# A change to a kernel

A Trainium2 kernel in raw Bass. Each change is traced through the code before it is run; then its result is given, and at the end why.

## The inputs

From the reference program:

~~~python
D_MODEL = 1024
BATCH = 1
SEQ = 512
DEPTH = 1
DEC_BATCH = 8
DEC_SEQ = 8
PAST_LEN = 2048
PAGE_SIZE = 128
SSM_WIDTH = D_MODEL // 2
SSM_GROUP = 16
SSM_GROUPS = SSM_WIDTH // SSM_GROUP
SSM_STATE = 64
DT_MIN = 0.001
DT_MAX = 0.1
SWA_HEADS = 8
SWA_KV_HEADS = 2
SWA_REP = SWA_HEADS // SWA_KV_HEADS
SWA_HEAD_DIM = 64
SWA_WIDTH = SWA_HEADS * SWA_HEAD_DIM
SWA_KV_WIDTH = SWA_KV_HEADS * SWA_HEAD_DIM
WINDOW = 128
REL_BUCKETS = 32
REL_MAX_DIST = 128
MEM_TOKENS = 256
MEM_HEADS = 4
MEM_HEAD_DIM = 128
MEM_WIDTH = MEM_HEADS * MEM_HEAD_DIM
N_BRANCHES = 3
IN_SPLITS = (SSM_WIDTH, SWA_WIDTH, SWA_KV_WIDTH, SWA_KV_WIDTH, MEM_WIDTH)
IN_COLS = sum(IN_SPLITS) + N_BRANCHES * D_MODEL
N_EXPERT_GROUPS = 4
EXPERTS_PER_GROUP = 8
N_EXPERTS = N_EXPERT_GROUPS * EXPERTS_PER_GROUP
TOP_K_IN_GROUP = 2
D_EXPERT = D_MODEL // 4
EPS = 1e-6
NEG_INF = -1e30
kernel_name = 'hybrid_s5_swa_sink_memx_hmoe_step'
~~~

The reference program's inputs, by name, type and shape:

~~~text
x_prompt: float32 [1, 512, 1024]
x_sample: float32 [8, 8, 1024]
cache_swa_k: float32 [1, 8, 128, 2, 64]
cache_swa_v: float32 [1, 8, 128, 2, 64]
state_ssm_re: float32 [1, 8, 32, 64]
state_ssm_im: float32 [1, 8, 32, 64]
cache_mem_k: float32 [1, 8, 256, 4, 128]
cache_mem_v: float32 [1, 8, 256, 4, 128]
mem_prompt: float32 [1, 256, 1024]
norm1_g: float32 [1, 1024]
w_in: float32 [1, 1024, 4864]
lam_re: float32 [1, 32, 64]
lam_im: float32 [1, 32, 64]
log_dt: float32 [1, 32]
bm_re: float32 [1, 32, 64, 16]
bm_im: float32 [1, 32, 64, 16]
cm_re: float32 [1, 32, 16, 64]
cm_im: float32 [1, 32, 16, 64]
d_skip: float32 [1, 512]
w_glu: float32 [1, 512, 512]
b_glu: float32 [1, 512]
sinks: float32 [1, 8]
rel_table: float32 [32, 8]
mem_norm_g: float32 [1, 1024]
w_mem_kv: float32 [1, 1024, 1024]
w_br_ssm: float32 [1, 512, 1024]
w_br_swa: float32 [1, 512, 1024]
w_br_mem: float32 [1, 512, 1024]
w_out: float32 [1, 1024, 1024]
norm2_g: float32 [1, 1024]
w_rg: float32 [1, 1024, 4]
b_rg: float32 [1, 4]
w_rexp: float32 [1, 1024, 32]
b_rexp: float32 [1, 32]
w_e_gate: float32 [1, 32, 1024, 256]
w_e_up: float32 [1, 32, 1024, 256]
w_e_down: float32 [1, 32, 256, 1024]
final_norm_g: float32 [1024]
~~~

## The kernel

This version passes the check below. Parts that the changes do not touch are left out, as marked.

~~~python
from contextlib import ExitStack
import concourse.bass as bass
from concourse import mybir
F32 = mybir.dt.float32
F32R = mybir.dt.float32r
U32 = mybir.dt.uint32
I32 = mybir.dt.int32
ALU = mybir.AluOpType
ACT = mybir.ActivationFunctionType
AX = mybir.AxisListType.X
P = 128
D = 1024
KT = D // P
NP_, NB, NQ = 512, 8, 8
T = NP_ + NB * NQ
TT = 5
ROWS = [128, 128, 128, 128, 64]
WROWS, WTOK = [64, 128, 128, 128, 128], [512, 0, 128, 256, 384]
# ... lines 19 to 26 left out
NE, DE = 32, 256
# ... lines 28 to 30 left out
BLK = NE + OVER
NPAIR, NPAIR_ALL = NE // 2, BLK // 2
# ... lines 33 to 42 left out
O_Z = 17408
O_O = 19712
O_H = O_Z
# ... lines 46 to 49 left out
O_RS, O_EPS, O_KTS = 30784, 30800, 30816
O_ID = 31360
# ... lines 52 to 54 left out
O_A = 34368
WORDS = 53136
REGIONS = [(0, O_TH), (O_TH, O_Z), (O_Z, O_A), (O_A, WORDS)]
# ... lines 58 to 78 left out
A_WG = O_A
# ... lines 80 to 94 left out
M_THE, M_HID, M_HT, M_YO = 26624, 27136, 27648, 28160
# ... lines 96 to 101 left out
SLOTS_E += [O_A + 14336, O_A + 16384, O_X, O_X + 2048, O_TH]
NSLOT = len(SLOTS_E)
assert max(SLOTS_E) + 2048 <= WORDS and O_X + 4096 <= O_TH
def plan_chunks():
# ... lines 106 to 114 stand in the diff
N_MAIN = 6 * NPAIR
N_CONST = 436
_at = [M_R]
def _take(n):
# ... lines 119 to 125 left out
R_SIDE = R_TM + 192
R_SEL = [O_X + 4096 + 128 * t for t in range(4)] + [R_SIDE]
assert R_SIDE + 512 <= O_A
R_NB, R_RA, R_OB, R_FL, R_OV = _take(96), _take(10), _take(10), _take(10), _take(10)
# ... lines 130 to 135 stand in the diff
    jobs = [f"u{t}" for t in range(TT)] + ["rsb"] + [f"kv{t}" for t in range(TT)] + ["kT"]
    jobs += [f"q{m}" for m in range(4)] + [f"K{i}" for i in range(8)]
    jobs += [f"VT{i}" for i in range(4)] + [f"U{i}" for i in range(4)] + [f"B{i}" for i in range(4)]
    jobs += [f"g0{d}" for d in range(8)] + [f"qm{m}" for m in range(4)] + [f"Y{i}" for i in range(4)]
    jobs += [f"g{j}" for j in range(EARLY)]
    jobs += [f"Z{i}" for i in range(4)] + [f"mm{i}" for i in range(4)] + ["kmT"]
# ... lines 142 to 163 left out
FILL = [1, 1, 1, 1, 1, 1, 1, 1, 1, 1, 2, 2, 4, 4, 4, 4]
def pieces_at(step):
    first = sum(FILL[:step])
    return PIECES[first:first + FILL[step]] if step < len(FILL) else PIECES[first:]
# ... lines 168 to 185 left out
def build(nc, small, ssm, h0, xT, x, memT, mem, wstream, wexp, bias, sbias, skT, sv, mkT, mv, cache_k, cache_v,
# ... lines 187 to 192 left out
    def regions(name, dtype):
        tensors = []
        with ExitStack() as stack:
            for i, (start, end) in enumerate(REGIONS):
                tensors.append(stack.enter_context(nc.sbuf_tensor(f"{name}{i}", [P, end - start], dtype)))
        return tensors
    sb, sr = regions("sb", F32), regions("sr", F32R)
    with ExitStack() as ctx:
        def sem(name):
            return ctx.enter_context(nc.semaphore(name))
        ps = [ctx.enter_context(nc.psum_tensor(f"ps{i}", [P, 1024], F32)) for i in range(4)]
        def view(tensors, off, dims, p0=0, pn=P):
            i = next(i for i, (_, end) in enumerate(REGIONS) if off < end) if isinstance(off, int) else 3
            start, end = REGIONS[i]
            if isinstance(off, int):
                assert off + sum(s * (n - 1) for s, n in dims if s > 0) < end
            return bass.AP(tensors[i], (off - start) + p0 * (end - start), [[end - start, pn]] + [[s, n] for s, n in dims])
        def at(off, *dims, p0=0, pn=P):
            return view(sb, off, dims, p0, pn)
        def r32(off, n):
            return view(sr, off, ((1, n),))
        def pat(i, off, *dims, p0=0, pn=P):
            return bass.AP(ps[i], p0 * 1024 + off, [[1024, pn]] + [[s, n] for s, n in dims])
        ident = at(O_ID, (1, 128))
        ps_ready = sem("ps_ready")
        ps_free = [sem(f"ps_free{i}") for i in range(4)]
        vec_step, act_step = sem("vec_step"), sem("act_step")
        w_ready = [sem(f"w_ready{i}") for i in range(RING)]
        w_used = sem("w_used")
        ld = {n: sem("ld_" + n) for n in ("small", "ssm", "const", "h0", "memT", "mem", "bias", "samp", "svn", "uc", "T",
                                          "rows", "wr", "gf")}
        ld_x4 = sem("ld_x4")
        ld_xT = [sem(f"ld_xT{i}") for i in range(4)]
        ld_row = [sem(f"ld_row{t}") for t in range(TT)]
        x_sq, consts_set, gx_ready, xn_ready = sem("x_sq"), sem("consts_set"), sem("gx_ready"), sem("xn_ready")
        rs_ready, diag_ready = sem("rs_ready"), sem("diag_ready")
        u_sb, kv_sb, kT_sb, kts_sb, q_sb = (sem(n) for n in ("u_sb", "kv_sb", "kT_sb", "kts_sb", "q_sb"))
        u_out, kvs_out, kz_out = sem("u_out"), sem("kvs_out"), sem("kz_out")
        ssm_act, ang_ready, par_ready, ssm_built = sem("ssm_act"), sem("ang_ready"), sem("par_ready"), sem("ssm_built")
        ks_sb, vt_sb, ug_sb = sem("ks_sb"), sem("vt_sb"), sem("ug_sb")
        scan, scanned = sem("scan"), sem("scanned")
        yc_sb, gelu_in, gelu_th, zc_ready, z_sb = sem("yc_sb"), sem("gelu_in"), sem("gelu_th"), sem("zc_ready"), sem("z_sb")
        qm_sb, memn, memsq, mkv_sb, kmT_sb, thg_sb, zz_ready = (sem(n) for n in (
            "qm_sb", "memn", "memsq", "mkv_sb", "kmT_sb", "thg_sb", "zz_ready"))
        qz_ready, sel_ready = sem("qz_ready"), sem("sel_ready")
        stat_ready, exp_ready, p_ready, pt_ready, o_sb = (sem(n) for n in (
            "stat_ready", "exp_ready", "p_ready", "pt_ready", "o_sb"))
        ld_kv = [sem(f"ld_kv{i}") for i in range(4)]
        gate_sb, gate_used, h_ready = sem("gate_sb"), sem("gate_used"), sem("h_ready")
        ss2, rt_ready, x2_ready, x2T_sb, gate_d, gate_e, m_onehot, oh_ready, idx_ready = (
            sem(n) for n in ("ss2", "rt_ready", "x2_ready", "x2T_sb", "gate_d", "gate_e", "m_onehot", "oh_ready", "idx_ready"))
        oh2_ready, tb2_ps, over_step, side_ready, wr_ready, rs_last, x2_gain = (
            sem(n) for n in ("oh2_ready", "tb2_ps", "over_step", "side_ready", "wr_ready", "rs_last", "x2_gain"))
        hi_ready, lo_ready, sel0_ready = sem("hi_ready"), sem("lo_ready"), sem("sel0_ready")
        xg_clear = sem("xg_clear")
        t_ready, svn_ready, up_sb, root_ready = sem("t_ready"), sem("svn_ready"), sem("up_sb"), sem("root_ready")
        k_out = [sem(f"k_out{i}") for i in range(4)]
        x2_out = [sem(f"x2_out{i}") for i in range(2)]
        ew_ready = [sem(f"ew_ready{i}") for i in range(NSLOT)]
        ew_used = sem("ew_used")
        xg_ready = [sem(f"xg_ready{i}") for i in range(2)]
        y_sent = [sem(f"y_sent{i}") for i in range(2)]
# ... lines 255 to 261 stand in the diff
            return J[job] % 4
        def filled(eng, job):
            eng.wait_ge(ps_ready, J[job] + 1)
        def free_count(job):
# ... lines 266 to 274 left out
        class Chain:
            def __init__(self, eng, step):
                self.eng, self.step, self.count, self.last = eng, step, {}, None
            def do(self, ins, to=None, value=None):
                to = self.step if to is None else to
                ins.then_inc(to, 1)
                self.count[id(to)] = self.count.get(id(to), 0) + 1
                self.last = (to, self.count[id(to)] if value is None else value)
            def free(self, ins, job):
                self.do(ins, ps_free[pair(job)], free_count(job))
            def settle(self):
                self.eng.wait_ge(*self.last)
        @block.sync
        def _(sp):
            sp.dma_start(at(O_SM, (1, N_SMALL)), small).then_inc(ld["small"], 16)
            for s in range(RING):
# ... lines 291 to 293 left out
                if s == 1:
                    for t in range(TT):
                        R = ROWS[t]
                        sp.dma_start(at(A_XR[t], (1, D), pn=R), x[t * 128:t * 128 + R, :]).then_inc(ld_row[t], 16)
                    sp.dma_start(at(A_XR[4], (1, D), p0=64, pn=64), x[512:576, :]).then_inc(ld_row[4], 16)
# ... lines 299 to 338 left out
            sp.wait_ge(xt_ps, NPAIR)
            load_gain()
            with sp.If(overflow(sp) > 0):
                for n in range(N_MAIN, len(CHUNKS)):
                    j = 2 * (CHUNKS[n][1] - NPAIR) + CHUNKS[n][3]
# ... lines 344 to 348 left out
                for s in range(2):
                    sp.wait_ge(y_sent[s], 16 * (NPAIR_ALL // 2))
            for s in range(2):
                sp.wait_ge(y_sent[s], 16 * (NPAIR // 2))
            for t in range(TT):
                R = WROWS[t]
                for k in range(2):
                    sp.dma_start(at(A_WG + t * 2048 + k * D, (1, D), pn=R),
                                 y_d[k * T + WTOK[t]:k * T + WTOK[t] + R, :]).then_inc(ld_row[t], 16)
            for t in range(TT):
                R = WROWS[t]
                sp.wait_ge(y_done, t + 1)
                sp.dma_start(out_y[WTOK[t]:WTOK[t] + R, :], at(O_H + t * D, (1, D), pn=R)).then_inc(y_st, 16)
            sp.wait_ge(y_st, 16 * TT)
        @block.tensor
        def _(pe):
# ... lines 365 to 378 left out
            def mm(*a, **kw):
                return signed(nc.tensor.matmul(*a, **kw))
            def three(out, w_hi, w_lo, x_hi, x_lo, start, stop, n=TH):
                mm(out, r32(w_hi, 128), r32(x_hi, n), start=start, stop=False)
                mm(out, r32(w_hi, 128), r32(x_lo, n), start=False, stop=False)
                return mm(out, r32(w_lo, 128), r32(x_hi, n), start=False, stop=stop)
            def turn_tile(*a):
                return signed(nc.tensor.transpose(*a))
            def columns(job, w, wstep, src, kts):
                take(job)
                p = pair(job)
                for half in range(2):
                    for kt in range(kts):
                        if job == "q0" and half == 0:
                            pe.wait_ge(xn_ready, kt + 1)
                        last = mm(pat(p, half * 512, (1, TH)), at(w + kt * wstep, (1, 128)),
                                  at(src + kt * T + half * TH, (1, TH)), start=(kt == 0), stop=(kt == kts - 1))
                return last
            def rows_of(job, off, w, wn, n, src, t, kts=KT, wstep=None, srcw=T):
                wstep = wn if wstep is None else wstep
                R = ROWS[t]
                for kt in range(kts):
                    if job == "u0" and off == 0:
                        pe.wait_ge(gx_ready, kt + 1)
                    last = mm(pat(pair(job), off, (1, n), pn=R), at(src + kt * srcw + t * 128, (1, R)),
                              at(w + kt * wstep, (1, n)), start=(kt == 0), stop=(kt == kts - 1))
                return last
            def side_by_side(job, src, ws):
                for kt in range(KT):
                    for i, (w, n) in enumerate(ws):
                        last = mm(pat(pair(job), 0, (1, n), p0=64 * i, pn=64), at(src + kt * T + 512, (1, 64)),
# ... lines 410 to 429 left out
            for t in range(TT):
                R = ROWS[t]
                last = mm(pat(pair("rsb"), t * 128, (1, R)), at(O_ONE, (1, 128), pn=R), at(O_DG + t * 128, (1, R), pn=R),
# ... lines 433 to 648 left out
            def piece(name):
# ... lines 650 to 656 left out
                if kind == "g":
                    half = "ab".index(name[-1])
# ... lines 659 to 661 left out
                    for kt in range(KT):
                        wo, xo = (n % 2) * 128 + kt * 256, kt * T + half * TH
                        if is_late(name):
                            last = three(pat(pair(name), 0, (1, TH)), wh + wo, w + wo, A_XH + xo, O_X + xo, kt == 0, kt == KT - 1)
                        else:
                            last = mm(pat(pair(name), 0, (1, TH)), at(w + wo, (1, 128)), at(O_X + xo, (1, TH)),
# ... lines 668 to 672 left out
                else:
# ... lines 674 to 678 left out
                    for half in range(2):
                        for kt in range(4):
                            wo, xo = (n % 4) * 512 + kt * 128, kt * T + half * TH
                            last = three(pat(pair(name), half * 512, (1, TH)), wh + wo, w + wo,
# ... lines 683 to 708 left out
            def turn_norm(t):
                R = WROWS[t]
                pe.wait_ge(h_ready, 4 * (t + 1))
                take(f"x2T{t}")
                for kt in range(KT):
                    last = turn_tile(pat(pair(f"x2T{t}"), kt * 128, (1, R)),
                                     at(O_H + t * D + kt * 128, (1, 128), pn=R), at(O_ID, (1, R), pn=R))
                last.then_inc(ps_ready, 1)
            def logits(t):
                R = WROWS[t]
# ... lines 719 to 722 left out
                for kt in range(KT):
                    last = mm(pat(pair(f"lg{t}"), 0, (1, 40), pn=R), at(M_X2T + (t % 2) * 1024 + kt * 128, (1, R)),
                              at(M_WR + kt * 40, (1, 40)), start=(kt == 0), stop=(kt == KT - 1))
                last.then_inc(ps_ready, 1)
            def ranks(t):
                R = WROWS[t]
# ... lines 729 to 731 left out
                last = mm(dst, at(R_TRI, (1, R), pn=R), at(R_M + t * 32, (1, 32), pn=R), start=True, stop=(t == 0))
                if t:
                    last = mm(dst, at(O_ONE, (1, R)), at(R_MC + (t - 1) * 32, (1, 32)), start=False, stop=True)
                last.then_inc(ps_ready, 1)
            def table(t):
                R = WROWS[t]
                pe.wait_ge(oh_ready, t + 1)
                take(f"tb{t}")
                for x in range(2):
                    for k in range(2):
                        last = mm(pat(pair(f"tb{t}"), 0, (1, 2 * NPAIR), p0=RB * x, pn=RB),
                                  at(R_RH + (t % 2) * 128 + k * RB, (1, RB), pn=R),
                                  at(R_EV + (t % 2) * 128 + k * 32 + x, (64, 2), (2, NPAIR), pn=R),
# ... lines 745 to 770 left out
            def first_rows(t):
                R = WROWS[t]
# ... lines 773 to 775 left out
                for kt in range(KT):
                    last = mm(pat(pair("xs"), kt * 128, (1, 128)), at(O_H + t * D + kt * 128, (1, 128), pn=R),
# ... lines 778 to 791 left out
            mm(pat(pair("cnt"), 0, (1, 32)), at(O_ONE, (1, 128)), at(R_MC + (TT - 1) * 32, (1, 32)),
# ... lines 793 to 799 left out
            def turn_rows(i):
                pe.wait_ge(xg_ready[i % 2], 16 * ((i + 1) // 2))
                wait_pos(pe, xT_sb, i)
                for kt in range(KT):
                    last = turn_tile(pat(0, kt * 128, (1, 128)), at(M_XG + (i % 2) * 1024 + kt * 128, (1, 128)), ident)
                last.then_inc(xt_ps, 1)
            def gate_up(i, h):
# ... lines 807 to 809 left out
                w = [weights_of(("gu", i, h, x)) for x in range(2)]
                for kt in range(4 * h, 4 * h + 4):
                    for x in range(2):
                        last = mm(pat(1, (i % 2) * 512, (1, 512), p0=RB * x, pn=RB),
# ... lines 814 to 820 left out
            def turn_hidden(i):
                pe.wait_ge(hid_ready, i + 1)
                wait_pos(pe, hT_sb, i)
                for c in range(2):
                    last = turn_tile(pat(2, c * 128, (1, 128)), at(M_HID + (i % 2) * 256 + c * 128, (1, 128)), ident)
                last.then_inc(hT_ps, 1)
            def down(i):
                pe.wait_ge(hT_sb, i + 1)
                wait_pos(pe, y_copied, i)
                w = [weights_of(("d", i, 0, x)) for x in range(2)]
                for half in range(2):
                    for c in range(2):
                        for x in range(2):
                            last = mm(pat(3, half * 512, (1, 512), p0=RB * x, pn=RB),
                                      at(M_HT + (i % 2) * 256 + c * 128 + RB * x, (1, RB)),
# ... lines 836 to 852 stand in the diff
                pe.wait_ge(ps_free[i], last_job // 4 + 1)
            def pairs(i0, i1):
                if i0:
# ... lines 856 to 862 stand in the diff
                pe.wait_ge(oh2_ready, 1)
                for x in range(2):
                    for n in range(10):
                        R = WROWS[n % TT]
# ... lines 867 to 873 stand in the diff
            fn = nc.scalar.activation
            for i in range(4):
                act.dma_start(at(O_XG + i * 2 * T, (1, 2 * T)), xT[:, i * 2 * T:(i + 1) * 2 * T]).then_inc(ld_xT[i], 16)
            act.dma_start(at(O_TH, (1, 2048)), ssm).then_inc(ld["ssm"], 16)
# ... lines 878 to 884 left out
            for t in range(TT):
                R = ROWS[t]
                act.wait_ge(ld_row[t], 16 if t < TT - 1 else 32)
# ... lines 888 to 890 left out
            fn(at(O_RS, (1, TT)), at(O_RS, (1, TT)), ACT.Sqrt, scale=1.0 / D, bias=at(O_EPS, (1, 1))).then_inc(root_ready, 1)
            def copy_out(job, dst, src, to, **kw):
                filled(act, job)
                c.free(fn(dst, src, ACT.Copy, **kw), job)
                act.wait_ge(*c.last)
                act.sem_inc(to, 1)
            def copy_sides(job, dst, n, to):
                filled(act, job)
                for i in range(2):
                    ins = fn(at(dst + i * n, (1, n), pn=64), pat(pair(job), 0, (1, n), p0=64 * i, pn=64), ACT.Copy,
                             scale=at(O_RS + 4, (1, 1), p0=64 * i, pn=64))
# ... lines 902 to 905 left out
                act.sem_inc(to, 1)
            act.wait_ge(rs_ready, 1)
            for t in range(TT - 1):
                R = ROWS[t]
                copy_out(f"u{t}", at(A_US + t * 512, (1, 512), pn=R), pat(pair(f"u{t}"), 0, (1, 512), pn=R), u_sb,
                         scale=at(O_RS + t, (1, 1), pn=R))
            copy_sides("u4", A_US + 4 * 512, 256, u_sb)
            for t in range(TT - 1):
                R = ROWS[t]
                copy_out(f"kv{t}", at(O_KV + t * 256, (1, 256), pn=R), pat(pair(f"kv{t}"), 0, (1, 256), pn=R), kv_sb,
                         scale=at(O_RS + t, (1, 1), pn=R))
            copy_sides("kv4", O_KV + 4 * 256, 128, kv_sb)
            copy_out("kT", at(O_KT, (1, T)), pat(pair("kT"), 0, (1, T)), kT_sb)
            for side in range(2):
                fn(at(O_KTS, (1, NP_), p0=64 * side, pn=64), at(O_KT, (1, NP_), p0=64 - 64 * side, pn=64), ACT.Copy)\
# ... lines 921 to 928 left out
            for d in range(8):
                filled(act, f"g0{d}")
                c.free(fn(at(O_TH + d * T, (TH, 2), (1, TH)), pat(pair(f"g0{d}"), 0, (512, 2), (1, TH)), ACT.Tanh, scale=0.5),
# ... lines 932 to 938 left out
            def early_gate(j):
                job = f"g{j}"
                filled(act, job)
                c.free(fn(at(O_UG + j * T, (TH, 2), (1, TH)), pat(pair(job), 0, (512, 2), (1, TH)), ACT.Tanh, scale=0.5), job)
            for i in range(4):
# ... lines 944 to 946 left out
                fn(at(A_GL + (i % 2) * 1024, (1, 1024), pn=NC), at(A_GL + (i % 2) * 1024, (1, 1024), pn=NC), ACT.Tanh,
                   scale=0.7978845608028654).then_inc(gelu_th, 1)
# ... lines 949 to 951 left out
            act.sem_inc(gate_sb, EARLY)
            for i in range(4):
                filled(act, f"Z{i}")
                for half in range(2):
                    ins = fn(at(O_Z + i * T + half * 4, (1, 4), (L, NC)), pat(pair(f"Z{i}"), half * 512, (NC, 4), (1, NC)),
                             ACT.Copy, scale=0.5)
                    if half:
# ... lines 959 to 962 left out
                act.sem_inc(z_sb, 1)
# ... lines 964 to 968 left out
            fn(at(O_RS + 8, (1, 2)), at(O_RS + 8, (1, 2)), ACT.Sqrt, scale=1.0 / D, bias=at(O_EPS, (1, 1))).then_inc(root_ready, 1)
            act.wait_ge(rs_ready, 2)
            for i in range(4):
                filled(act, f"mm{i}")
                c.do(fn(at(A_MKV + i * 256, (1, 256)), pat(pair(f"mm{i}"), 0, (1, 256)), ACT.Copy, scale=at(O_RS + 8, (1, 1))))
                copy_out(f"mm{i}", at(A_MKV + 1024 + i * 256, (1, 256)), pat(pair(f"mm{i}"), 512, (1, 256)), mkv_sb,
                         scale=at(O_RS + 9, (1, 1)))
            copy_out("kmT", at(A_KMT, (1, 1024)), pat(pair("kmT"), 0, (1, 1024)), kmT_sb)
            act.wait_ge(par_ready, 1)
            for m in range(4):
                filled(act, f"G{m}")
                c.free(fn(at(A_THG + m * T, (TH, 2), (1, TH)), pat(pair(f"G{m}"), 0, (512, 2), (1, TH)), ACT.Tanh, scale=0.5,
                          bias=at(O_SM + S_BG + m, (1, 1))), f"G{m}")
            act.wait_ge(*c.last)
            act.sem_inc(thg_sb, 1)
            def stat(n, k):
                return O_SM + S_ST + (n % 2) * 28 + 4 * k
            def exponentials(n):
# ... lines 987 to 997 left out
                else:
                    for m in range(4 if kind == "m" else 1):
                        ins = fn(at(sc + m * 256, (1, 256)), pat(pair(f"S{n}"), m * 256, (1, 256)), ACT.Exp, scale=MEM_SCALE,
# ... lines 1001 to 1004 left out
            def turned(n):
# ... lines 1006 to 1010 left out
                if kind == "ws":
                    c.do(fn(at(pt, (1, 512)), pat(p, 0, (1, 512)), ACT.Copy))
                    ins = fn(at(pt + 512, (1, 512), pn=8), pat(p, 512, (1, 512), pn=8), ACT.Copy)
                else:
                    w = 256 if kind == "ms" else (512 if kind == "w" and a == 0 else 1024)
                    ins = fn(at(pt, (1, w)), pat(p, 0, (1, w)), ACT.Copy)
                c.free(ins, f"T{n}")
                act.wait_ge(*c.last)
                act.sem_inc(pt_ready, 1)
            def output(n):
# ... lines 1021 to 1023 left out
                if kind == "w":
                    ins = fn(at(O_O + 2 * b * T + a * 128, (T, 2), (1, 128)), pat(p, 0, (128, 2), (1, 128)), ACT.Copy)
                elif kind == "m":
                    ins = fn(at(O_O + 2304 + a * 128, (T, 4), (1, 128)), pat(p, 0, (128, 4), (1, 128)), ACT.Copy)
                c.free(ins, f"O{n}")
                act.wait_ge(*c.last)
                act.sem_inc(o_sb, 1)
            def rotated(n):
# ... lines 1032 to 1037 left out
                for kv in range(2):
                    for side in range(2):
                        ins = fn(at(O_O + 2 * kv * T + 512, (NQ, NB), (T, 2), (1, NQ), p0=64 * side, pn=64),
                                 pat(pair(f"R{n}"), 8 * side, (32, NB), (16, 2), (1, NQ), p0=64 * kv, pn=64), ACT.Copy)
# ... lines 1042 to 1045 left out
                act.sem_inc(o_sb, 1)
            def gate_half(name):
                j, half = int(name[1:-1]), "ab".index(name[-1])
# ... lines 1049 to 1051 left out
                c.free(fn(at(gate_slot(j) + half * TH, (1, TH)), pat(pair(name), 0, (1, TH)), ACT.Tanh, scale=0.5), name)
                if half:
                    act.wait_ge(*c.last)
                    act.sem_inc(gate_sb, 1)
            def high_weights(block):
                b = block_index(block)
                act.wait_ge(w_ready[b % RING], 16 * (b // RING + 1))
                fn(r32(HI_AT[block], 2048), at(raw_at(b), (1, WB)), ACT.Copy).then_inc(hi_ready, 1)
            def high(dst, src, n):
                fn(r32(dst, n), at(src, (1, n)), ACT.Copy).then_inc(hi_ready, 1)
# ... lines 1062 to 1121 left out
            def copy_x2T(t):
                R = WROWS[t]
# ... lines 1124 to 1127 left out
            def shift(b):
                filled(act, f"w{b}0")
                fn(at(R_SIDE + b * 128, (1, 256), pn=64), pat(pair(f"w{b}0"), 0, (1, 256), p0=64, pn=64), ACT.Copy)\
                    .then_inc(side_ready, 1)
            for t in range(TT):
                R = WROWS[t]
# ... lines 1134 to 1142 left out
                fn(at(M_JUNK, (1, D), pn=R), at(O_H + t * D, (1, D), pn=R), ACT.Square, accum_out=ss).then_inc(ss2, 1)
                act.wait_ge(ss2, t + 1)
                fn(ss, ss, ACT.Sqrt, scale=1.0 / D, bias=at(O_EPS, (1, 1), pn=R)).then_inc(rt_ready, 1)
            act.wait_ge(rs_last, 1)
            act.wait_ge(x2_gain, 1)
            last = at(M_X2, (1, D), pn=WROWS[4])
            fn(last, last, ACT.Copy, scale=at(R_SS + 4, (1, 1), pn=WROWS[4])).then_inc(x2_ready, 1)
# ... lines 1150 to 1152 left out
            def rows_turned(i):
                act.wait_ge(xt_ps, i + 1)
                wait_pos(act, gu_ps, i - 1)
                fn(at(M_XGT + (i % 2) * 1024, (1, 1024)), pat(0, 0, (1, 1024)), ACT.Copy).then_inc(xT_sb, 1)
            def hidden_turned(i):
                act.wait_ge(hT_ps, i + 1)
                wait_pos(act, y_ps, i - 1)
                fn(at(M_HT + (i % 2) * 256, (1, 256)), pat(2, 0, (1, 256)), ACT.Copy).then_inc(hT_sb, 1)
            def gate(i):
                act.wait_ge(gu_ps, i + 1)
                wait_pos(act, hid_ready, i - 1)
                fn(at(M_THE + (i % 2) * 256, (1, 256)), pat(1, (i % 2) * 512, (1, 256)), ACT.Tanh, scale=0.5)\
                    .then_inc(th_ready, 1)
            def pairs(i0, i1):
                if i0:
                    rows_turned(i0)
                for i in range(i0, i1):
                    if i > i0:
                        hidden_turned(i - 1)
                    gate(i)
                    if i < i1 - 1:
# ... lines 1174 to 1187 stand in the diff
                act.wait_ge(y_sum, t + 1)
# ... lines 1189 to 1196 stand in the diff
            v = nc.vector
            def sm(k, n=32, p0=0, pn=P):
                return at(O_SM + S_T + 32 * k, (1, n), p0=p0, pn=pn)
            def op(ins, settle=True):
                c.do(ins)
                if settle:
                    c.settle()
# ... lines 1204 to 1227 left out
            c.settle()
# ... lines 1229 to 1233 left out
            c.settle()
            dve.sem_inc(diag_ready, 1)
# ... lines 1236 to 1273 left out
            c.settle()
# ... lines 1275 to 1280 left out
            c.settle()
            dve.sem_inc(xn_ready, 1)
# ... lines 1283 to 1299 left out
            for hf in range(2):
# ... lines 1301 to 1312 left out
                c.settle()
            filled(dve, "kv4")
            for hf in range(2):
# ... lines 1316 to 1326 left out
                c.settle()
# ... lines 1328 to 1330 left out
            for i in range(8):
# ... lines 1332 to 1338 left out
                c.settle()
                dve.sem_inc(ks_sb, 1)
# ... lines 1341 to 1356 left out
            dve.sem_inc(par_ready, 1)
# ... lines 1358 to 1368 left out
            c.settle()
# ... lines 1370 to 1400 left out
            dve.sem_inc(scanned, 1)
# ... lines 1402 to 1485 left out
            def select(n):
# ... lines 1487 to 1490 left out
                if UNITS[n][0] == "ws":
# ... lines 1492 to 1495 left out
                    dve.sem_inc(sel_ready, 1)
# ... lines 1497 to 1511 left out
            dve.sem_inc(qz_ready, 1)
# ... lines 1513 to 1585 left out
            def add_h(b, t):
                R, job = WROWS[t], f"w{b}{t}"
# ... lines 1588 to 1590 left out
                h = at(O_H + t * D + b * 256, (1, 256), pn=R)
                c.free(v.scalar_tensor_tensor(h, pat(pair(job), 0, (1, 256), pn=R), 0.5, h, ALU.mult, ALU.add), job)
                c.settle()
                dve.sem_inc(h_ready, 1)
            def add_sides(b):
                job = f"w{b}0"
                h = [at(O_H + (b + i) * 256, (1, 256), pn=64) for i in range(2)]
# ... lines 1598 to 1603 left out
                c.settle()
                dve.sem_inc(h_ready, 2)
            def inverse_norm(t):
                ss = at(R_SS + t, (1, 1), pn=WROWS[t])
                dve.wait_ge(rt_ready, t + 1)
                c.do(v.reciprocal(ss, ss), rs_last if t == TT - 1 else None)
                c.settle()
            def norm(t):
                R = WROWS[t]
# ... lines 1613 to 1621 left out
                c.do(v.scalar_tensor_tensor(at(M_X2 + (t % 2) * 1024, (1, D), pn=R), at(O_H + t * D, (1, D), pn=R),
                                            at(R_SS + t, (1, 1), pn=R), at(M_G2, (1, D), pn=R), ALU.mult, ALU.mult), x2_ready)
            def choose(t):
                R, lg, gm, ix = WROWS[t], R_LG + 40 * t, R_GM + 8 * t, R_IX + 8 * t
# ... lines 1626 to 1629 left out
                c.settle()
# ... lines 1631 to 1644 left out
                c.settle()
# ... lines 1646 to 1653 left out
            def place_rows(t):
                R, mk = WROWS[t], R_MK + 32 * t
# ... lines 1656 to 1658 left out
                c.settle()
                op(v.tensor_reduce(at(R_RA + t, (n5, 2), pn=R), at(R_TM, (32, 2), (1, 32), pn=R), AX, ALU.add))
                c.do(v.tensor_tensor(at(R_RH + (t % 2) * 128, (RB, 2), (1, RB), pn=R), at(R_ROW, (0, 2), (1, RB), pn=R),
                                     at(R_RA + t, (n5, 2), (0, RB), pn=R), ALU.is_equal), oh_ready)
            def select_first(t):
                R, mk, sel, tmp = WROWS[t], R_MK + 32 * t, R_SEL[t], R_SIDE + 128
                c.settle()
                for k in range(2):
                    op(v.scalar_tensor_tensor(at((sel, tmp)[k], (RB, 2), (1, RB), pn=R),
                                              at(R_RH + (t % 2) * 128 + k * RB, (0, 2), (1, RB), pn=R), at(R_SS + t, (1, 1), pn=R),
# ... lines 1669 to 1671 left out
            def first_turned():
# ... lines 1673 to 1675 left out
                c.settle()
                dve.sem_inc(xt_ps, 1)
                dve.sem_inc(xT_sb, 1)
            def add_table(t):
# ... lines 1680 to 1685 left out
                else:
                    c.free(v.scalar_tensor_tensor(at(M_IDX, (128, 2), (1, NPAIR)).bitcast(U32), pat(pair(f"tb{t}"), 0, (16, 2), (1, 16)),
                                                  -1.0, at(R_TB, (16, 2), (1, 16)), ALU.mult, ALU.add), f"tb{t}")
                c.settle()
# ... lines 1690 to 1720 left out
            dve.sem_inc(idx_ready, 1)
# ... lines 1722 to 1724 left out
            c.settle()
# ... lines 1726 to 1728 left out
            c.settle()
# ... lines 1730 to 1743 left out
            op(v.tensor_reduce(at(R_W0, (1, n5)), at(R_GE, (4, n5), (1, 4)), AX, ALU.add), False)
            op(v.tensor_scalar(at(R_W1, (1, n5)), at(R_ED, (1, n5)), 1.0, None, ALU.add))
            op(v.tensor_tensor(at(R_W0, (1, n5)), at(R_W0, (1, n5)), at(R_W1, (1, n5)), ALU.mult))
            op(v.reciprocal(at(R_W0, (1, n5)), at(R_W0, (1, n5))))
            op(v.tensor_scalar(at(R_W0, (1, n5)), at(R_W0, (1, n5)), 0.5, None, ALU.mult))
            op(v.tensor_tensor(at(R_W1, (1, n5)), at(R_W0, (1, n5)), at(R_ED, (1, n5)), ALU.mult))
            def hidden(i):
                dve.wait_ge(th_ready, i + 1)
                g, u = pat(1, (i % 2) * 512, (1, 256)), pat(1, (i % 2) * 512 + 256, (1, 256))
                th, hid = at(M_THE + (i % 2) * 256, (1, 256)), at(M_HID + (i % 2) * 256, (1, 256))
                v.scalar_tensor_tensor(th, th, 1.0, g, ALU.add, ALU.mult).then_inc(t_ready, 1)
                dve.wait_ge(t_ready, i + 1)
                wait_pos(dve, hT_ps, i - 1)
                v.tensor_tensor(hid, th, u, ALU.mult).then_inc(hid_ready, 1)
# ... lines 1758 to 1771 stand in the diff
            with dve.If(overflow(dve) > 0):
                ra, ob, fl, ov = (at(o, (1, 10)) for o in (R_RA, R_OB, R_FL, R_OV))
                op(v.tensor_tensor(at(R_TM, (32, 10), (1, 32)), at(R_MK, (32, 10), (1, 32)), at(ovo, (0, 10), (1, 32)), ALU.mult))
# ... lines 1775 to 1787 left out
                numbers(R_TB, NPAIR, OVER // 2)
                pairs(NPAIR, NPAIR_ALL)
                dve.wait_ge(ld["gf"], 32)
            c = main
            def combine(t):
# ... lines 1793 to 1803 stand in the diff
                h = at(O_H + t * D, (1, D), pn=R)
                ss = at(R_SS + 8 + t, (1, 1), pn=R)
                dve.wait_ge(rootf, t + 1)
                if t == 0:
                    dve.wait_ge(ld["gf"], 16)
# ... lines 1809 to 1818 stand in the diff
            def store(dst, src):
                pool.dma_start(dst, src).then_inc(out_st, 16)
                stores[0] += 1
            pool.wait_ge(consts_set, 3)
# ... lines 1823 to 1873 left out
            for t in range(TT):
                R = WROWS[t]
                filled(pool, ("p7", "p7", "p7", "p7", "p15")[t])
                pool.dma_start(at(O_H + t * D, (1, D), pn=R), x[WTOK[t]:WTOK[t] + R, :])\
# ... lines 1878 to 1882 left out
            for t in range(TT):
                R = WROWS[t]
                if t == TT - 1:
# ... lines 1886 to 1888 left out
                    nc.gpsimd.tensor_tensor(at(M_X2, (1, D), pn=R), at(O_H + t * D, (1, D), pn=R), at(M_G2, (1, D), pn=R),
# ... lines 1890 to 1898 left out
            def gather(i):
                wait_pos(pool, xt_ps, i - 1)
                pool.indirect_dma_start(
                    out=at(M_XG + (i % 2) * 1024, (1, D)), out_offset=None, in_=x2_d[:, :],
                    in_offset=bass.IndirectOffsetOnAxis(at(M_IDX + 128 + i, (1, 1)).bitcast(U32), 0),
# ... lines 1904 to 1909 stand in the diff
                    bounds_check=PAIRS - 1, oob_is_err=False).then_inc(y_sent[i % 2], 16)
            def pairs(i0, i1):
                if i0:
                    gather(i0)
                gather(i0 + 1)
                for i in range(i0, i1):
                    if i + 2 < i1:
                        gather(i + 2)
                    if i > i0:
                        scatter(i - 1)
                scatter(i1 - 1)
                for s in range(2):
                    pool.wait_ge(y_sent[s], 16 * (i1 // 2))
            pairs(0, NPAIR)
            with pool.If(overflow(pool) > 0):
# ... lines 1925 to 1935 stand in the diff
    return w.reshape(-1, P, w.shape[1]).transpose(1, 0, 2).reshape(P, -1)
def kernel(**inputs):
    import numpy as np
    import concourse.bacc as bacc
# ... lines 1940 to 1960 left out
    at = np.cumsum([0, 512, 512, 256, 512])
# ... lines 1962 to 1980 left out
    gu = cat([a["w_e_gate"][0], a["w_e_up"][0]], axis=2).reshape(NE, KT, P, 2 * DE).transpose(0, 2, 1, 3).reshape(NE, P, -1)
    dn = a["w_e_down"][0].reshape(NE, 2, P, D).transpose(0, 2, 1, 3).reshape(NE, P, -1)
    wexp = cat([gu, dn], axis=2)
# ... lines 1984 to 2028 left out
~~~

## The check

Each version is built for the chip and then run in the instruction-level simulator with its race detector on. The run must end, and the outputs must be finite and agree with the reference within bounds. A version can fail by a data race, a semaphore race, a deadlock, NaN or inf, wrong values, a read of memory that it has not written, or a refusal by the build. The simulator fills memory that was never written with NaN and refuses most reads of bytes that still belong to an earlier tile.

## Change 1, to the kernel above

~~~diff
--- before.py
+++ after.py
@@ -106,9 +106,8 @@
     chunks = []
     for first, end in ((0, NPAIR), (NPAIR, NPAIR_ALL)):
         for i in range(first, end + 1):
-            gate_up = [("gu", i, h, x) for h in range(2) for x in range(2)] if i < end else []
-            down = [("d", i - 1, 0, x) for x in range(2)] if i > first else []
-            chunks += down + gate_up if i == end - 1 else gate_up + down
+            chunks += [("gu", i, h, x) for h in range(2) for x in range(2)] if i < end else []
+            chunks += [("d", i - 1, 0, x) for x in range(2)] if i > first else []
     return chunks
 CHUNKS = plan_chunks()
 CHUNK_AT = {name: n for n, name in enumerate(CHUNKS)}
@@ -130,6 +129,8 @@
 R_W0, R_W1, R_SS = _take(TT), _take(TT), _take(16)
 R_RH, R_EV, R_TB = _take(256), _take(256), _take(64)
 R_BV, R_CNT = R_LG, R_TM
+R_DG = R_RH
+PE_TILES = {4: 0, 2: 2, 3: 1}
 assert 10 * OVER <= 40 * TT
 assert _at[0] <= O_Z
 def plan_jobs():
@@ -255,7 +256,7 @@
         xt_ps, xT_sb, gu_ps, th_ready, hid_ready, hT_ps, hT_sb, y_ps, y_copied = (
             sem(n) for n in ("xt_ps", "xT_sb", "gu_ps", "th_ready", "hid_ready", "hT_ps", "hT_sb", "y_ps", "y_copied"))
         ssf, rootf, y_sum, y_done, y_st = (sem(n) for n in ("ssf", "rootf", "y_sum", "y_done", "y_st"))
-        row_weighted, h_first = sem("row_weighted"), sem("h_first")
+        more_ps, y_rest, diag_w = sem("more_ps"), sem("y_rest"), sem("diag_w")
         out_st = sem("out_st")
         block = ctx.enter_context(nc.Block())
         def pair(job):
@@ -836,17 +837,20 @@
                                       at(w[x] + c * 1024 + half * 512, (1, 512)), start=(c == 0), stop=(c == 1))
                 last.then_inc(y_ps, 1)
                 owed.append((ew_used, 2))
+            def own_rows(t):
+                for half in range(2):
+                    mm(pat(PE_TILES[t], half * 512, (1, 512)), ident, at(O_H + t * D + half * 512, (1, 512)), start=True, stop=False)
             def body(i, first, last):
-                if last:
-                    turn_hidden(i - 1)
-                    down(i - 1)
                 gate_up(i, 0)
-                if not first and not last:
+                if not first:
                     turn_hidden(i - 1)
                 gate_up(i, 1)
                 if not last:
                     turn_rows(i + 1)
-                if not first and not last:
+                else:
+                    own_rows(4)
+                    turn_hidden(i)
+                if not first:
                     down(i - 1)
             for i in range(4):
                 last_job = max(j for j in J.values() if j % 4 == i)
@@ -856,7 +860,6 @@
                     turn_rows(i0)
                 for i in range(i0, i1):
                     body(i, first=(i == i0), last=(i == i1 - 1))
-                turn_hidden(i1 - 1)
                 down(i1 - 1)
             pairs(0, NPAIR)
             with pe.If(overflow(pe) > 0):
@@ -867,7 +870,18 @@
                         last = mm(pat(2, 512, (1, OVER // 2), p0=RB * x, pn=RB), at(R_TM + n * RB, (1, RB), pn=R),
                                   at(R_BV + n * OVER + x, (2, OVER // 2), pn=R), start=(n == 0), stop=(n == 9))
                 last.then_inc(tb2_ps, 1)
+                pe.wait_ge(y_rest, 1)
                 pairs(NPAIR, NPAIR_ALL)
+            pe.wait_ge(ld_row[0], 32)
+            for t in (2, 3):
+                own_rows(t)
+            pe.wait_ge(diag_w, 1)
+            for t in (2, 3, 4):
+                pe.wait_ge(ld_row[t], 48 if t < TT - 1 else 64)
+                for half in range(2):
+                    last = mm(pat(PE_TILES[t], half * 512, (1, 512)), at(R_DG + (t - 2) * 128, (1, 128)),
+                              at(A_WG + t * 2048 + half * 512, (1, 512)), start=False, stop=True)
+                last.then_inc(more_ps, 1)
         @block.scalar
         def _(act):
             c = Chain(act, act_step)
@@ -1174,14 +1188,11 @@
                         rows_turned(i + 1)
                 hidden_turned(i1 - 1)
             pairs(0, NPAIR)
+            act.wait_ge(y_ps, NPAIR)
+            fn(at(M_YO + 1536, (1, 512)), pat(3, 512, (1, 512)), ACT.Copy).then_inc(y_rest, 1)
             with act.If(overflow(act) > 0):
                 pairs(NPAIR, NPAIR_ALL)
-            def first_weight(t):
-                R, y = WROWS[t], at(A_WG + t * 2048, (1, D), pn=WROWS[t])
-                act.wait_ge(ld_row[t], 48 if t < TT - 1 else 64)
-                fn(y, y, ACT.Copy, scale=at(R_W0 + t, (1, 1), pn=R)).then_inc(row_weighted, 1)
             fn(at(R_SS + 15, (1, 1)), at(O_EPS, (1, 1)), ACT.Sqrt)
-            first_weight(1)
             for t in range(TT):
                 R = WROWS[t]
                 ss = at(R_SS + 8 + t, (1, 1), pn=R)
@@ -1189,8 +1200,6 @@
                 fn(at(M_JUNK, (1, D), pn=R), at(O_H + t * D, (1, D), pn=R), ACT.Square, accum_out=ss).then_inc(ssf, 1)
                 act.wait_ge(ssf, t + 1)
                 fn(ss, ss, ACT.Sqrt, scale=1.0 / D, bias=at(O_EPS, (1, 1), pn=R)).then_inc(rootf, 1)
-                for late in ((2, 3), (4,), (), (), ())[t]:
-                    first_weight(late)
         @block.vector
         def _(dve):
             c = Chain(dve, vec_step)
@@ -1758,14 +1767,20 @@
             def result(i):
                 dve.wait_ge(y_ps, i + 1)
                 wait_pos(dve, y_sent[i % 2], 16 * (i // 2))
-                v.tensor_copy(at(M_YO + (i % 2) * 1024, (1, 1024)), pat(3, 0, (1, 1024))).then_inc(y_copied, 1)
+                n = 512 if i == NPAIR - 1 else 1024
+                v.tensor_copy(at(M_YO + (i % 2) * 1024, (1, n)), pat(3, 0, (1, n))).then_inc(y_copied, 1)
+            def weight_diagonals():
+                for t in (2, 3, 4):
+                    c.do(v.tensor_scalar(at(R_DG + (t - 2) * 128, (1, 128)), ident, at(R_W0 + t, (1, 1)), None, ALU.mult))
+                c.settle()
+                dve.sem_inc(diag_w, 1)
             def pairs(i0, i1):
                 for i in range(i0, i1):
-                    if i == i1 - 1:
+                    hidden(i)
+                    if i > i0:
                         result(i - 1)
-                    hidden(i)
-                    if i0 < i < i1 - 1:
-                        result(i - 1)
+                    if i == NPAIR - 4:
+                        weight_diagonals()
                 result(i1 - 1)
             pairs(0, NPAIR)
             main, c = c, Chain(dve, over_step)
@@ -1793,11 +1808,13 @@
                 R = WROWS[t]
                 h = at(O_H + t * D, (1, D), pn=R)
                 dve.wait_ge(ld_row[t], 48 if t < TT - 1 else 64)
-                if t == 0:
-                    op(v.scalar_tensor_tensor(h, at(A_WG, (1, D), pn=R), at(R_W0, (1, 1), pn=R), h, ALU.mult, ALU.add))
+                if t not in PE_TILES:
+                    op(v.scalar_tensor_tensor(h, at(A_WG + t * 2048, (1, D), pn=R), at(R_W0 + t, (1, 1), pn=R), h, ALU.mult, ALU.add))
+                    rest = h
                 else:
-                    dve.wait_ge(h_first, t)
-                c.do(v.scalar_tensor_tensor(h, at(A_WG + t * 2048 + D, (1, D), pn=R), at(R_W1 + t, (1, 1), pn=R), h,
+                    dve.wait_ge(more_ps, t - 1)
+                    rest = pat(PE_TILES[t], 0, (1, D), pn=R)
+                c.do(v.scalar_tensor_tensor(h, at(A_WG + t * 2048 + D, (1, D), pn=R), at(R_W1 + t, (1, 1), pn=R), rest,
                                             ALU.mult, ALU.add), y_sum)
             def finish(t):
                 R = WROWS[t]
@@ -1809,10 +1826,15 @@
                 op(v.reciprocal(ss, ss))
                 c.do(v.scalar_tensor_tensor(h, h, ss, at(M_GF, (1, D), pn=R), ALU.mult, ALU.mult), y_done)
             combine(0)
-            for t in range(TT):
-                if t + 1 < TT:
-                    combine(t + 1)
-                finish(t)
+            combine(1)
+            finish(0)
+            finish(1)
+            combine(2)
+            combine(3)
+            finish(2)
+            combine(4)
+            finish(3)
+            finish(4)
         @block.gpsimd
         def _(pool):
             stores = [0]
@@ -1904,6 +1926,8 @@
                     bounds_check=T - 1, oob_is_err=False).then_inc(xg_ready[i % 2], 16)
             def scatter(i):
                 pool.wait_ge(y_copied, i + 1)
+                if i == NPAIR - 1:
+                    pool.wait_ge(y_rest, 1)
                 pool.indirect_dma_start(
                     out=y_d[:, :], out_offset=bass.IndirectOffsetOnAxis(at(M_IDX + i, (1, 1)).bitcast(U32), 0),
                     in_=at(M_YO + (i % 2) * 1024, (1, D)), in_offset=None,
@@ -1925,11 +1949,6 @@
                 pool.wait_ge(idx_ready, 3)
                 pool.wait_ge(ld["gf"], 16)
                 pairs(NPAIR, NPAIR_ALL)
-            for t in range(1, TT):
-                R = WROWS[t]
-                h = at(O_H + t * D, (1, D), pn=R)
-                pool.wait_ge(row_weighted, t)
-                nc.gpsimd.tensor_tensor(h, h, at(A_WG + t * 2048, (1, D), pn=R), ALU.add).then_inc(h_first, 1)
             pool.wait_ge(out_st, 16 * stores[0])
 def columns_block(w, cols):
     w = w[:, cols]
~~~

### Trace

1. Hunks in order.
- plan_chunks: for the last pair, gate_up chunks now come before down chunks.
- R_DG = R_RH (words), and PE_TILES maps tiles 4, 2, 3 to ps0, ps2, ps1.
- Semaphores row_weighted and h_first go; more_ps, y_rest and diag_w come.
- PE: own_rows, a new last body, one turn_hidden moved, a y_rest wait before overflow pairs, and tail matmuls.
- ACT: copies ps3 words 512..1023 to M_YO+1536 and increments y_rest; first_weight goes.
- DVE: result copies 512 words for pair 15, weight_diagonals is added, the pair loop is uniform, and combine/finish are regrouped.
- Pool: scatter(15) also waits for y_rest; the h additions go.

2. Do chunks still match their consumption? NE=32, so NPAIR=16. At i=15 the plan gives gu15 (4 chunks), then d14; at i=16 it gives d15. PE's body(15) runs gate_up(15,0), turn_hidden(14), gate_up(15,1), own_rows(4), turn_hidden(15), down(14), then down(15). Middle trip i=7 runs gu7 h0, gu7 h1, d6, as planned. Trip 0 has only gu0. The orders agree.

3. Is there a cycle at the end of the pairs? turn_hidden(15) needs hid_ready 16. DVE runs hidden(15) before result(14), with th_ready 16 from ACT gate(15) after gu_ps 16, and that follows gate_up(15,1). The wait for hT_sb 15 needs ACT hidden_turned(14), which waits for hT_ps 15 (turn_hidden(14), done) and y_ps 14 (down(13), in body 14). down(14) waits for y_copied 14, from result(13) in DVE trip 14. down(15) waits for y_copied 15 (result(14), after y_ps 15) and hT_sb 16, whose producer needs hT_ps 16 and y_ps 14. Every wait has an earlier producer. No deadlock.

4. PSUM reuse. own_rows(4) overwrites ps0, which ACT reads in rows_turned(15). The wait at the head of gate_up is left out, but its matmuls read M_XGT, so xT_sb is presumably waited there. own_rows(3) overwrites ps1: hid_ready 16, met at turn_hidden(15), covers both gate(15) and hidden(15). own_rows(2) overwrites ps2: hT_sb 16, met at down(15), covers its reader. In the overflow branch turn_rows(16) destroys the tile-4 sum in ps0, but the last overflow body calls own_rows(4) again with start=True. Both halves start their own bank, and the later start=False matmul adds where bits are set. Outside the overflow branch, sound.

5. New operands. ident against h gives h; the diagonal R_DG against y gives w0*y per row. Tiles 2, 3, 4 have R=128, so no short-row contents multiply zero. DVE's rest is a single PSUM input, with the other tensor in SBUF, which the Trainium skill's PSUM page permits. Legal.

6. R_DG takes 384 words over R_RH (256) and the first 128 of R_EV. Their PE readers are the table jobs, finished before the index table. R_W0 is settled by op before pairs. Overflow lines 1775 to 1787 are left out, so whether they touch R_EV cannot be seen. diag_w is incremented after settle, at i=12 only.

7. The split of the last result. Pair 15 uses slot 1, words M_YO+1024..2047. DVE writes 1024..1535, ACT writes 1536..2047. They read ps3's first and second bank respectively, so no bank conflict arises. scatter(15) waits for y_copied 16 and y_rest 1, so its input is complete.

8. Who reads slot 1 before that? scatter(13) does, a DMA reading `at(M_YO + (i % 2) * 1024, (1, D))` = M_YO+1024..2047, with completion on y_sent[1]. Completions there: pairs 1,3,5,7,9,11,13, so 7*16=112. DVE's result(15) has `wait_pos(dve, y_sent[i % 2], 16 * (i // 2))` = 112, which closes the lower half. ACT has only `act.wait_ge(y_ps, NPAIR)` before its write to M_YO+1536.

9. Does y_ps 16 imply y_sent[1] 112 some other way? y_ps 16 comes from down(15), which waits for hT_sb 16 and y_copied 15. y_copied 15 is result(14), which waited for y_sent[0] >= 112: scatters 0 to 12 of even index. result(13) waited for y_sent[1] >= 96: scatters up to 11. No printed wait on this path covers scatter(13). Pool order does not help: gather(15) is issued at i=13, before scatter(12), while scatter(13) is issued at i=14 and scatter(14) at i=15. Completion of a different scatter says nothing of it; the Trainium skill's DMA page says DMAs through one engine are not ordered and that only the full completion count is proof. SP's printed y_sent waits come after all main loads, and ACT takes nothing from them. The weight loads in lines 299 to 338 are left out, yet their shown release is ew_used. So ACT's write to words 1536..2047 is unordered with scatter(13)'s read.

10. The new `pe.wait_ge(ld_row[0], 32)`. ld_row[0] starts at 16 from x, then two y_d loads add 16 each, both in flight, to 48. The value 32 can be met by a mix, eight from each. This wait is not needed for own_rows' data, but it is a wait that different increments can meet. The later waits for 48 and 64 are totals. It is a second suspect, reached after step 9's write.

11. The tail. more_ps reaches 1, 2, 3 for t = 2, 3, 4, matching `t - 1`. combine overwrites h only after more_ps, hence after own_rows read it. combine runs in order 0..4, so y_sum t+1 names tile t; finish needs rootf t+1, in order too. For t=1, op settles before h is reread. combine(4) before finish(3) waits on nothing from finish. Removed semaphores have neither waits nor increments left.

12. Weighing: values, loop order and, outside the overflow branch, PSUM reuse hold. The uncovered write-after-read on the upper half of M_YO slot 1, between ACT's copy and scatter(13), exists on every input and comes before the ld_row[0] wait. The forecast is a data race, with the semaphore race as the next possibility.

Verdict before the run: it fails with a data race (chance of passing: 10 in 100).

### Result

The version failed with a data race.

~~~text
RaceCondition: Single-core race (core 0)
WRITE(sb2) without proper synchronization with prior op READ(sb2) that updates y_sent1 to 112, but this WRITE only waited on y_sent1 >= 96. The prior op is SDMA packets on SWDGE queue 0 (qPoolDynamic) engines 0,1,2,3,4,5,6,7,8,9,10,11,12,13,14,15 (#97 on engine 0).
Prior Instruction I-8255 :  PL DMACopy out=[dt.float32@expert_rows_set:[[1024, 1152], [1, 1024]]] in=[dt.float32@sb2_set+11776:[[16960, 128], [1, 1024]], dt.uint32@sb2_set+12813:[[16960, 128], [1, 1]], R[Pool_val_1151_8253]] queue=qPoolDynamic mode=Copy oob_is_err=False cce_op=AluOpType.bypass single_packet=False ant_dge_precooked=False  update:S[y_sent1]+=16
Current Instruction I-6442 : ACT Activation wait:S[y_ps]>=16 out=[dt.float32@sb2_set+12288:[[16960, 128], [1, 512]]] in=[dt.float32@ps3_set+512:[[1024, 128], [1, 512]], 0, 1, 0] func=ActivationFunctionType.Copy  update:S[y_rest]++1
~~~

## Trying a fix

Steps 8 and 9 found it: ACT's copy (I-6442, y_ps 16) writes sb2+12288, M_YO+1536, while scatter(13) (I-8255, y_sent1 to 112) reads from sb2+11776; only 96 was inherited. ACT needs 112. Step 10's partial ld_row[0] wait is completed to 48 as well.

~~~diff
--- before.py
+++ after.py
@@ -873,5 +873,5 @@
                 pe.wait_ge(y_rest, 1)
                 pairs(NPAIR, NPAIR_ALL)
-            pe.wait_ge(ld_row[0], 32)
+            pe.wait_ge(ld_row[0], 48)
             for t in (2, 3):
                 own_rows(t)
@@ -1190,4 +1190,5 @@
             pairs(0, NPAIR)
             act.wait_ge(y_ps, NPAIR)
+            act.wait_ge(y_sent[(NPAIR - 1) % 2], 16 * ((NPAIR - 1) // 2))
             fn(at(M_YO + 1536, (1, 512)), pat(3, 512, (1, 512)), ACT.Copy).then_inc(y_rest, 1)
             with act.If(overflow(act) > 0):
~~~

The new ACT wait names the seven odd scatters through 13, the same 112 that result(15) uses. Scatter 15 raises the count only after y_rest, so after this wait; no cycle arises because scatter(13) needs only y_copied 14. The value 48 is ld_row[0]'s full total, and its loads need nothing from the PE tail. The remaining risk is R_DG against left-out uses of R_EV in the overflow branch. Chance of passing: 86 in 100.

The patched version passed the check.

The pass confirms the added `y_sent` wait, which cures the fault; the patched version was not run on a chip. The wait for 48 asks for all three loads on `ld_row[0]`. No run tested it alone, so the need for it is not proven. `own_rows(2)` and `own_rows(3)` need neither `y_d` load, so their overlap with the rest of those loads is given up. How `R_EV` is used in overflow stays unseen.

## Why change 1 failed

Before the change DVE copied the whole slot behind its own wait for the slot's previous scatter; a copy moved to ACT leaves that cover behind. The rule, from the Trainium skill's DMA page: only the full completion count shows that a DMA is done. ACT had waited, through `y_ps` 16, only for scatters older than scatter(13), and those say nothing of its read. A chip could be harmed: a late scatter would send pair 15's words to pair 13's rows. Whether timing ever exposes this is not run.

The trace in hindsight. The forecast was right, and by the true cause; steps 8 and 9 decided it. One detail of step 3 does not match the code: `hidden_turned(14)` has `wait_pos(act, y_ps, i - 1)`, which asks for `y_ps` 13, from `down(12)`, not 14 from `down(13)`. The weaker wait leaves the finding of no deadlock as it was. Step 9's "Completion of a different scatter says nothing of it" is too broad: within one queue of one DMA engine a later packet's write comes after an earlier packet's read, so a later scatter can order the read on the engines they share. No scatter that ACT's path waited for is later than scatter(13), so the finding stands. Step 10's second suspect, `pe.wait_ge(ld_row[0], 32)`, was not reported, and the patched version waits for 48, which is 16 + 32, so no run confirms or clears it. The first result settles the doubt about the left-out lines in step 9: no hidden wait covered ACT. Step 4 rested on a presumed `xT_sb` wait in the left-out head of `gate_up`, and step 6 could not see the overflow lines. The patched version passed with both as they were, but a pass does not show those lines, nor that the overflow branch was taken.

To carry over. When part of a write to a rotating buffer moves to another engine, order that engine's write after the buffer's last DMA reader: by its own wait for the slot's full completion count, or by a wait for something that comes after such a wait on another engine. The wait that the old writer keeps does not by itself cover the new one.
